# A change to a kernel

A Trainium2 kernel in raw Bass. Each change is traced through the code before it is run; then its result is given, and at the end why.

## The inputs

From the reference program:

~~~python
D_MODEL = 1024
BATCH = 1
SEQ = 512
DEPTH = 1
DEC_BATCH = 8
DEC_SEQ = 4
PAST_LEN = 512
PAGE_SIZE = 128
HEAD_DIM = 64
ATTN_PATTERNS = ((128, 1), (512, 4), (2048, 16))
N_ATTN_GROUPS = len(ATTN_PATTERNS)
HEADS_PER_GROUP = 4
N_HEADS = N_ATTN_GROUPS * HEADS_PER_GROUP
ATTN_WIDTH = N_HEADS * HEAD_DIM
ATTN_MIX_WIDTH = HEADS_PER_GROUP * HEAD_DIM
ROT_DIM = HEAD_DIM // 4
ROPE_THETA = 500000.0
CONV_CH = D_MODEL // 2
CONV_WIDTH = 31
N_BRANCHES = 2
IN_WIDTH = 3 * ATTN_WIDTH + 2 * CONV_CH + N_BRANCHES * D_MODEL
N_EXPERT_GROUPS = 4
EXPERTS_PER_GROUP = 8
N_EXPERTS = N_EXPERT_GROUPS * EXPERTS_PER_GROUP
TOP_K = 2
D_EXPERT = D_MODEL // 2
MOE_BLOCK = 128
DN_ALPHA = (2 * DEPTH) ** 0.25
DN_BETA = (8 * DEPTH) ** -0.25
LN_EPS = 1e-5
SCALE = HEAD_DIM ** -0.5
NEG_INF = -1e30
kernel_name = "dilated_conv_hier_moe_decoder_step"
~~~

The reference program's inputs, by name, type and shape:

~~~text
x_prompt: float32 [1, 512, 1024]
x_sample: float32 [8, 4, 1024]
cache_kv_w128: float32 [1, 8, 128, 2, 4, 64]
cache_kv_w512: float32 [1, 8, 512, 2, 4, 64]
cache_kv_w2048: float32 [1, 8, 512, 2, 4, 64]
state_conv: float32 [1, 8, 30, 512]
w_in: float32 [1, 1024, 5376]
b_in: float32 [1, 5376]
w_dw: float32 [1, 31, 512]
b_dw: float32 [1, 512]
conv_ln_g: float32 [1, 512]
conv_ln_b: float32 [1, 512]
w_conv_out: float32 [1, 512, 1024]
b_conv_out: float32 [1, 1024]
w_attn_out: float32 [1, 256, 1024]
w_o: float32 [1, 1024, 1024]
ln1_g: float32 [1, 1024]
ln1_b: float32 [1, 1024]
w_router_group: float32 [1, 1024, 4]
b_router_group: float32 [1, 4]
w_router_expert: float32 [1, 1024, 32]
b_router_expert: float32 [1, 32]
w_expert_gate: float32 [1, 32, 1024, 512]
w_expert_up: float32 [1, 32, 1024, 512]
w_expert_down: float32 [1, 32, 512, 1024]
ln2_g: float32 [1, 1024]
ln2_b: float32 [1, 1024]
~~~

## The kernel

This version passes the check below. Parts that the changes do not touch are left out, as marked.

~~~python
from contextlib import ExitStack
import numpy as np
import concourse.bass as bass
from concourse import mybir
from concourse.alu_op_type import AluOpType as ALU
F32 = mybir.dt.float32
F32R = mybir.dt.float32r
BF16 = mybir.dt.bfloat16
I32 = mybir.dt.int32
ACT = mybir.ActivationFunctionType
AX_X = mybir.AxisListType.X
P = 128
D = 1024
KD = D // P
SEQ, NB, NT = 512, 8, 4
NS = NB * NT
N = SEQ + NS
HALF = N // 2
# ... lines 19 to 25 left out
HEADS, HD = 4, 64
WIN = (128, 512, 2048)
PAST = 512
ALPHA = 2 ** 0.25
EPS = 1e-5
SCALE = HD ** -0.5
NEG = -1e30
NGRP, NPER = 4, 8
NE = NGRP * NPER
FE = 512
KF = FE // P
BLK = 96
OVER = (2 * N) // BLK
NBLK = NE + OVER
LEVELS = (N - 1) // BLK
SLOTS = 2
CHUNK = 2048
OOB = 1 << 20
TILES = [(t * P, min(P, N - t * P)) for t in range((N + P - 1) // P)]
NTT = len(TILES)
SKEYS = 3 * P + 3 * NS
PKEYS = SEQ + 2 * P
def constants():
    half = HD // 8
# ... lines 50 to 62 left out
    before = np.triu(np.ones((P, P), np.float32), 1)
# ... lines 64 to 78 left out
    token = np.zeros((P, 2, NTT), np.float32)
# ... lines 80 to 89 left out
def build(nc, a, o):
# ... lines 91 to 102 left out
    with ExitStack() as ctx:
        def sb(name, cols, dt=F32, parts=P):
# ... lines 105 to 107 left out
        with nc.sbuf_tensor("region_a", [P, 12288], F32) as ea, nc.sbuf_tensor("region_b", [P, 12288], F32) as eb, nc.sbuf_tensor("z_conv_gates", [P, (MT - V0 - 6) * N], F32) as z2, \
# ... lines 109 to 118 left out
        gidx, rowgate_t = sb("token_rows", NBLK, I32), sb("row_gates", NBLK)
# ... lines 120 to 122 left out
        ps = ctx.enter_context(nc.psum_tensor("ps", [P, 8, 512], F32))
        eye, rot, before = ci[:, 0:P], ci[:, P:2 * P], ci[:, 2 * P:3 * P]
        iota_r = ci[:, 3 * P:3 * P + BLK]
        iota_b = ci[:, 3 * P + BLK:3 * P + BLK + NBLK]
        iota_e = ci[:, 3 * P + BLK + NBLK:3 * P + BLK + NBLK + NE]
        token = ci[:, 3 * P + BLK + NBLK + NE:].rearrange("p (k t) -> p k t", k=2)
# ... lines 129 to 144 left out
        wo = eb[:, 0:KD * D].rearrange("p (k n) -> p k n", k=KD)
# ... lines 146 to 148 left out
        wo_hi = ea_split[:, 0:KD * D].rearrange("p (k n) -> p k n", k=KD)
        wo_lo = eb_split[:, 0:KD * D].rearrange("p (k n) -> p k n", k=KD)
# ... lines 151 to 155 left out
        wco = xt_t[:, 0:CT * D].rearrange("p (k n) -> p k n", k=CT)
# ... lines 157 to 168 left out
        onesb = sb("ones_count", P, BF16)[:, :]
        beforeb = sb("before_count", P, BF16)[:, :]
# ... lines 171 to 179 left out
        wrv = sc[:, 2 * D:2 * D + KD * 36].rearrange("p (k n) -> p k n", k=KD)
        br = sb("b_router", 36)[:, :]
        hrow = z2[:, 0:2048].rearrange("p (s d) -> p s d", s=2)
        xrow = vt_t[:, 0:2 * D].rearrange("p (s d) -> p s d", s=2)
        g1row, b1row = sc[:, 0:D], sc[:, D:2 * D]
        hcol = xt_t[:, 3 * D:4 * D].rearrange("p (k n) -> p k n", k=KD)
        def ln_cols(first, width=1):
            return [small[:, 18 * q + first:18 * q + first + width] for q in range(2)]
        stats, mv, var_e, sd, rs, nmr = ln_cols(0, 12), ln_cols(12, 2), ln_cols(14), ln_cols(15), ln_cols(16), ln_cols(17)
        logits = sb("logits", NTT * 36)
        lg = logits[:, :].rearrange("p (t c) -> p t c", c=36)
        gates = sb("gate_weights", NTT * 2)
        gw = gates[:, :].rearrange("p (k t) -> p k t", k=2)
        mb = sb("choices", NTT * NE, BF16)[:, :].rearrange("p (t e) -> p t e", e=NE)
        at_col = [0]
        def route(*dims):
            n, c = int(np.prod(dims)), at_col[0]
            at_col[0] += n
            names = "abc"[:len(dims)]
            v = vt_t[:, c:c + n]
# ... lines 200 to 215 stand in the diff
            keep_col[0] += n
            names = "abc"[:len(dims)]
            v = wa_t[:, c:c + n]
            return v if len(dims) == 1 else v.rearrange(f"p ({' '.join(names)}) -> p {' '.join(names)}",
                                                        **{names[i]: dims[i] for i in range(1, len(dims))})
        oh, prod, ohg = keep(2, NTT, NE), keep(2, NTT, NE), keep(2, NTT, NE)
        rk, ok, qk, pen = (keep(2, NTT) for _ in range(4))
        cnt, nov, ovst, ovend, ovf = keep(NE), keep(NE), keep(NE), keep(2, NE), keep(OVER + 1)
        ov_le, ohb = keep(OVER, NE), keep(NK, 2, OVER)
        tab_ov = keep(2, OVER)
        ohr_ov = at_t[:, 0:NK * BLK].rearrange("p (i r) -> p i r", r=BLK)
# ... lines 227 to 231 left out
        xg = [xt_t[0:BLK, s * D:(s + 1) * D] for s in range(SLOTS)]
        yo = [vt_t[0:BLK, s * D:(s + 1) * D] for s in range(SLOTS)]
        ecols = [[sc_split[:, s * 1536 + h * 768:s * 1536 + (h + 1) * 768].rearrange("p (k c) -> p k c", k=KD) for h in range(2)]
                 for s in range(SLOTS)]
        act_g, hid = xt_t[0:BLK, 2 * D:2 * D + FE], xt_t[0:BLK, 2 * D + FE:3 * D]
        hcols = [xt_split[:, 3 * D + h * 384:3 * D + (h + 1) * 384].rearrange("p (k c) -> p k c", k=KF) for h in range(2)]
# ... lines 238 to 256 left out
        dve_chain, pool_steps, sp_steps = sem("dve_chain"), sem("pool_steps"), sem("sp_steps")
# ... lines 258 to 276 left out
        xrow_loaded = [sem(f"xrow_loaded{s}") for s in range(2)]
        rows1_loaded, wr_loaded = sem("rows1_loaded"), sem("wr_loaded")
        y_ps, y_used, hvar, hsd, hdone = (
            sem(x) for x in ("y_ps", "y_used", "hvar", "hsd", "hdone"))
        h_stored = [sem(f"h_stored{s}") for s in range(2)]
        ht_ps, ht_sb, lg_ps, lg_sb = sem("ht_ps"), sem("ht_sb"), sem("lg_ps"), sem("lg_sb")
        rmax, rexp, mset, cnt_ps, sel_set, idx_ps, idx_set = (
            sem(x) for x in ("rmax", "rexp", "mset", "cnt_ps", "sel_set", "idx_ps", "idx_set"))
# ... lines 285 to 321 left out
        def _(sp_e):
            def store_rows():
# ... lines 324 to 333 left out
                for g, dst in enumerate((kv0s, kv1s, kv2s)):
                    w = dst.shape[2]
                    for t in range(NT):
                        sp_e.dma_start(dst[0, :, w - NT + t].rearrange("b two h e -> b (two h e)"),
                                       skv[t:NS:NT, g].rearrange("p two c -> p (two c)")).then_inc(stored, 16)
            def load_x(h):
                half = slice(4 * h * N, 4 * (h + 1) * N)
                sp_e.dma_start(xt_t[:, half], a["x_columns"][:, half]).then_inc(x_loaded[h], 16)
            def load_pair(j, pair):
                sp_e.dma_start(wring[:, j % 2].rearrange("p k n -> p (k n)"), w_pairs[pair]).then_inc(win_loaded[j % 2], 16)
            def copy_batch(b):
                for g, dst in enumerate((kv0s, kv1s, kv2s)):
                    w = caches[g].shape[1]
                    keep = dst.shape[2] - NT
                    src = caches[g][bass.ds(b, 1), w - keep:w].rearrange("o s two h e -> (o s two h e)").rearrange("(c f) -> c f", c=32)
                    sp_e.dma_start(dst[0, bass.ds(b, 1), 0:keep].rearrange("o s two h e -> (o s two h e)").rearrange("(c f) -> c f", c=32), src).then_inc(copied, 16)
# ... lines 350 to 385 left out
            load_gu(0, "u", GU_PLACE["u"][0])
            for t in range(NTT):
                c0, n = TILES[t]
                if t == 0:
                    sp_e.dma_start(g1row, a["ln1_g"][0].partition_broadcast(P)).then_inc(rows1_loaded, 16)
                    sp_e.dma_start(b1row, a["ln1_b"][0].partition_broadcast(P)).then_inc(rows1_loaded, 16)
                    sp_e.dma_start(wrv[:, :, 0:4], a["w_router_group"][0].rearrange("(k p) n -> p k n", p=P)).then_inc(wr_loaded, 16)
                    sp_e.dma_start(wrv[:, :, 4:36], a["w_router_expert"][0].rearrange("(k p) n -> p k n", p=P)).then_inc(wr_loaded, 16)
                if t >= 2:
# ... lines 395 to 401 stand in the diff
            load_down(1, DN_PLACE[1])
            sp_e.wait_ge(g_ps, 1)
            load_gu(2, "g", GU_PLACE["g"][0])
            sp_e.wait_ge(u_ps2, 1)
            load_gu(2, "u", GU_PLACE["u"][0])
            def turn(e, odd):
                sp_e.wait_ge(g_ps, e - 1)
                load_gu(e, "g", GU_PLACE["g"][odd])
                sp_e.wait_ge(dn_ps, e - 2)
# ... lines 411 to 422 left out
            sp_e.wait_ge(idx_set, 1)
# ... lines 424 to 426 left out
            with sp_e.If(count > 0):
                with sp_e.Fori(0, count) as i:
                    e = sp_e.value_load(over_i[0:1, bass.ds(i, 1)], min_val=0, max_val=NE - 1)
                    for n, src in enumerate((wg_d, wu_d)):
# ... lines 431 to 436 left out
            for t, (c0, n) in enumerate(TILES):
                sp_e.dma_start(fh[t][0:n], y_dram[c0:c0 + n]).then_inc(fin_loaded[t], 16)
            for t, (c0, n) in enumerate(TILES):
# ... lines 440 to 444 left out
        def _(pe):
            def project(n, s, c, whole=True):
                pe.wait_ge(tile_free, n + 1)
                for half in range(2):
                    cols = slice(half * HALF, (half + 1) * HALF)
                    out, tile = ps[:, 2 * c + half, 0:HALF], slice(c * P, (c + 1) * P)
                    for k in range(KD):
                        if whole:
                            last = pe.matmul(out, wring[:, s, k, tile], xt[:, k, cols], start=k == 0, stop=k == KD - 1)
                            continue
                        pe.matmul(out, w_hi[:, s, k, tile], x_hi[:, k, cols], start=k == 0, stop=False)
                        pe.matmul(out, w_hi[:, s, k, tile], x_lo[:, k, cols], start=False, stop=False)
                        last = pe.matmul(out, w_lo[:, s, k, tile], x_hi[:, k, cols], start=False, stop=k == KD - 1)
# ... lines 458 to 476 left out
            def gate_quarter(q):
                u = q // 2
                t, half, j = u // 2, u % 2, 13 + u // 4
# ... lines 480 to 529 left out
            def cached_keys(i):
# ... lines 531 to 535 left out
                for tile in range(6):
                    g = (0, 1, 1, 1, 1, 2)[tile]
                    q = qbd[:, 2 * g + hp, b * NT:(b + 1) * NT, :].rearrange("p t j -> p (t j)")
                    c0 = g * P + hp * 64 + b * 8
                    if g == 1:
                        t = tile - 1
                        q, c0, w = q[:, 2 * t:2 * t + 2], c0 + 2 * t, 2
# ... lines 543 to 659 left out
            pe.wait_ge(wco_loaded, 16)
            pe.wait_ge(wa_loaded, 16)
            for m in range(KD):
                s = 4 * (m % 2)
                if m >= 2:
                    pe.wait_ge(br_used, m - 1)
                for half in range(2):
                    cols = slice(half * HALF, (half + 1) * HALF)
                    for k in range(CT):
                        pe.matmul(ps[:, s + half, 0:HALF], wco[:, k, m * P:(m + 1) * P], acc[:, k, cols], start=k == 0, stop=k == CT - 1)
# ... lines 670 to 694 stand in the diff
                        pe.matmul(out, ga_hi[:, k, c0:c0 + n], wo_lo[:, k, cols], start=False, stop=False)
                        last = pe.matmul(out, ga_lo[:, k, c0:c0 + n], wo_hi[:, k, cols], start=False, stop=k == KD - 1)
                return last
            pe.wait_ge(br_used, KD - 1)
            for k in range(KD - 2):
                if k % 2 == 0:
                    pe.wait_ge(w_split, SPLIT + k // 2 + 1)
                pe.wait_ge(x_split, 2 + k + 1)
                for t in range(2):
                    rows_out(t, [k])
            pe.wait_ge(w_split, SPLIT + 4)
# ... lines 706 to 736 stand in the diff
            last.then_inc(idx_ps, 1)
            def turn_rows(src):
                for k in range(KD):
                    last = pe.transpose(ps[:, k // 4, (k % 4) * P:(k % 4) * P + BLK], src[:, k:D:KD], eye[0:BLK, 0:BLK])
                return last
            def columns(e, s, rounds):
                pe.wait_ge(gathered[s], 16 * rounds)
                turn_rows(xg[s]).then_inc(xgt_ps, 1)
            def rows_of(e, s, w, bank, done, between):
# ... lines 746 to 756 left out
                last.then_inc(done, 1)
# ... lines 758 to 762 left out
            def down(e, s, place, high, between):
# ... lines 764 to 768 left out
                for c in range(2):
# ... lines 770 to 772 left out
                    for k in range(2 * c, 2 * c + 2):
                        for half in range(2):
                            out, cols = ps[0:BLK, 6 + half, :], slice(half * 512, (half + 1) * 512)
                            pe.matmul(out, hh[:, k, :], hi[:, k, cols], start=k == 0, stop=False)
                            pe.matmul(out, hh[:, k, :], lo[:, k, cols], start=False, stop=False)
                            last = pe.matmul(out, hl[:, k, :], hi[:, k, cols], start=False, stop=k == KF - 1)
# ... lines 779 to 787 left out
            pe.wait_ge(idx_set, 1)
# ... lines 789 to 804 left out
            last.then_inc(idx_ps, 1)
# ... lines 806 to 826 left out
        def _(ac):
            ac.dma_start(colb[:, :], a["columns"]).then_inc(columns_loaded, 16)
            ac.sem_inc(tile_free, 2)
            for h in range(2):
                ac.wait_ge(x_loaded[h], 16)
                ac.copy(x_hi[:, 4 * h:4 * h + 4, :], xt[:, 4 * h:4 * h + 4, :]).then_inc(x_high, 1)
# ... lines 833 to 836 left out
            ac.dma_start(br[:, 0:4], a["b_router_group"][0].partition_broadcast(P)).then_inc(br_loaded, 16)
            ac.dma_start(br[:, 4:36], a["b_router_expert"][0].partition_broadcast(P)).then_inc(br_loaded, 16)
# ... lines 839 to 843 left out
            def high(s, c, first_use):
# ... lines 845 to 847 left out
                ac.copy(w_hi[:, s, :, tile], wring[:, s, :, tile]).then_inc(w_high, 1)
# ... lines 849 to 864 left out
            def gate_unit(u):
                t, half = divmod(u, 2)
# ... lines 867 to 869 left out
            def conv_rows(_):
                ac.wait_ge(u_ps, 1)
                ac.copy(urow_p[0:PAD, :], ps[0:PAD, 6, :])
                ac.copy(urow_s[0:NS, :], ps[0:NS, 7, :]).then_inc(u_sb, 1)
            def key_rows(m):
# ... lines 875 to 877 left out
                g, c0 = m // 2, (m % 2) * 2
                if m < 2:
                    ac.copy(krow[0:32, m % 2], ps[0:32, 6 + m % 2, :].rearrange("p (r c) -> p r c", r=4)).then_inc(k_sb, 1)
                    dst = kv0p[0, 0].rearrange("(p r) two h e -> p r two (h e)", r=4)[:, :, 0, c0 * HD:c0 * HD + P]
                    src = krow[0:32, m % 2]
                else:
                    ac.copy(krow[:, m % 2], ps[:, 6 + m % 2, :].rearrange("p (r c) -> p r c", r=4)).then_inc(k_sb, 1)
# ... lines 885 to 904 left out
            def conv_silu(_):
# ... lines 906 to 908 left out
            def attend(i):
# ... lines 910 to 913 left out
                if 1 <= i <= 16:
# ... lines 915 to 918 left out
                    ac.copy(prt[:, j % 2, 3:6, :], ps[:, 5, 0:3 * P].rearrange("p (m k) -> p m k", m=3)).then_inc(pt_act, 1)
# ... lines 920 to 932 left out
            for j in range(4):
                ac.copy(wo_hi[:, 2 * j:2 * j + 2, :], wo[:, 2 * j:2 * j + 2, :]).then_inc(w_high, 1)
            for m in range(KD):
                ac.wait_ge(merged, m + 1)
                ac.copy(ga_hi[:, m, :], ga[:, m, :]).then_inc(x_high, 1)
            def columns_out(t):
                c1, n1 = TILES[t]
                ac.wait_ge(ht_ps, t + 1)
                if t >= 1:
                    ac.wait_ge(lg_ps, t)
                ac.copy(hcol[:, :, 0:n1], ps[:, 4:6, :].rearrange("p b (k c) -> p (b k) c", k=4)[:, :, 0:n1]).then_inc(ht_sb, 1)
            def root(t):
                n = TILES[t][1]
                ac.wait_ge(hvar, t + 1)
                ac.activation(sd[t % 2][0:n], var_e[t % 2][0:n], ACT.Sqrt).then_inc(hsd, 1)
            root(0)
            root(1)
            columns_out(0)
            columns_out(1)
            for t in range(2, NTT):
                root(t)
                columns_out(t)
            def split_high(w, e, c, place, rounds, done):
                if c == 0:
                    ac.wait_ge(raw_loaded[place], 16 * rounds)
                    if done is not None:
# ... lines 959 to 965 stand in the diff
                for c in range(2):
                    split_high(w, 0, c, GU_PLACE[w][0], 1, None)
            ac.wait_ge(rmax, 1)
# ... lines 969 to 978 stand in the diff
            def hidden_high(e, place=hcols):
                ac.wait_ge(hid_ps_set, e + 1)
                ac.copy(place[0], hid_ps).then_inc(ht_high, 1)
            def rows_back(e, s, rounds):
                ac.wait_ge(dn_ps, e + 1)
                if rounds is not None:
                    ac.wait_ge(scattered[s], 16 * rounds)
                col = slice(e, e + 1) if isinstance(e, int) else bass.ds(e, 1)
                ac.activation(yo[s].rearrange("p (h n) -> p h n", h=2), ps[0:BLK, 6:8, :], ACT.Identity, scale=rowgate[:, col]).then_inc(yo_sb, 1)
# ... lines 988 to 1023 left out
            for c in range(2):
                if c == 0:
                    ac.wait_ge(raw_loaded[DN_PLACE[1]], 16 * (NE // 2))
                part = slice(c * CHUNK, (c + 1) * CHUNK)
                ac.copy(high_part["g"][:, part], raw[DN_PLACE[1]][:, part]).then_inc(high_set["d"], 1)
# ... lines 1029 to 1031 left out
            ac.wait_ge(idx_set, 1)
# ... lines 1033 to 1042 left out
            for t, (c0, n) in enumerate(TILES):
                ac.wait_ge(hvar, NTT + t + 1)
                ac.activation(sd[t % 2][0:n], var_e[t % 2][0:n], ACT.Sqrt).then_inc(hsd, 1)
        @block.vector
        def _(ve):
            chain = [0]
            def link(ins):
                chain[0] += 1
                ins.then_inc(dve_chain, 1)
                ve.wait_ge(dve_chain, chain[0])
            for h in range(2):
                ve.wait_ge(x_high, h + 1)
                ve.tensor_tensor(x_lo[:, 4 * h:4 * h + 4, :], xt[:, 4 * h:4 * h + 4, :], x_hi[:, 4 * h:4 * h + 4, :].bitcast(F32),
                                 ALU.subtract).then_inc(x_split, 1)
# ... lines 1057 to 1077 left out
            for c, dst, win in conv_parts():
                ve.tensor_scalar(dst, win(0), wdw_c[:, c:c + 1], bdw_c[:, c:c + 1], ALU.mult, ALU.add).then_inc(conv_step, 1)
            with ve.Fori(1, TAPS) as k:
                for j, (c, dst, win) in enumerate(conv_parts()):
                    ve.wait_ge(conv_step, 8 * k + j - 7)
                    ve.scalar_tensor_tensor(dst, win(k), wdw_c[:, bass.ds(k * CT + c, 1)], dst, ALU.mult, ALU.add).then_inc(conv_step, 1)
# ... lines 1084 to 1086 left out
            def rotate(m):
# ... lines 1088 to 1090 left out
                ve.tensor_tensor(v2(rtmp[:, m % 2, :]), ps[:, 2 + 2 * (m % 2):4 + 2 * (m % 2), 0:HALF], v2(sin), ALU.mult).then_inc(rot_used, 1)
                link(ve.tensor_tensor(zqkv[:, m, :], zqkv[:, m, :], cos, ALU.mult))
                ve.wait_ge(rot_used, m + 1)
                ve.tensor_tensor(zqkv[:, m, :], zqkv[:, m, :], rtmp[:, m % 2, :], ALU.add).then_inc(rotated, 1)
# ... lines 1095 to 1107 left out
            def sample_turn(_):
# ... lines 1109 to 1111 left out
                ve.tensor_scalar(nmx_s, nmx_s, -SCALE, None, ALU.mult).then_inc(smax, 1)
                ve.wait_ge(sprob, 1)
                link(ve.reciprocal(rinv_s, l_s))
                ve.tensor_scalar(sp, sp, rinv_s, None, ALU.mult).then_inc(spn, 1)
# ... lines 1116 to 1127 left out
            def conv_mean(_):
# ... lines 1129 to 1131 left out
                for half, q0, q1 in ((0, 0, HALF // 4), (1, HALF // 4, P)):
                    n = 4 * (q1 - q0)
                    for c in range(CT):
                        ve.tensor_tensor(by_time[:, c, q0:q1, :], acc[:, c, 4 * q0:4 * q1].rearrange("p (q r) -> p q r", r=4),
                                         ps[:, 2 + half, 0:n].rearrange("p (q r) -> p q r", r=4), ALU.subtract).then_inc(cen_sb, 1)
                ve.tensor_tensor(cen[:, :, SEQ:N], acc[:, :, SEQ:N], ps[:, 3, HALF - NS:HALF].unsqueeze(1).broadcast_to([P, CT, NS]),
                                 ALU.subtract).then_inc(cen_sb, 1)
            def conv_var(_):
                ve.wait_ge(var_ps, 1)
                ve.tensor_scalar(rstd_c, rstd_c, EPS, None, ALU.add).then_inc(veps, 1)
            def conv_root(_):
# ... lines 1143 to 1145 left out
                ve.tensor_tensor(cen.rearrange("p c (h n) -> p c h n", h=2), cen.rearrange("p c (h n) -> p c h n", h=2),
                                 rstd_c.unsqueeze(1).broadcast_to([P, CT, 2, HALF]), ALU.mult).then_inc(cnorm, 1)
            def mask_max(i):
# ... lines 1149 to 1156 left out
                link(ve.tensor_tensor_reduce(prob[:, s, 0:SEQ], sv[:, 0:SEQ], pmask[:, r * SEQ:(r + 1) * SEQ], 1.0, -3e38,
                                             ALU.add, ALU.max, pmx[:, 0:1]))
                link(ve.tensor_tensor_reduce(prob[:, s, SEQ:PKEYS], sv[:, SEQ:PKEYS], pmask[:, 4 * SEQ:4 * SEQ + 2 * P], 1.0, pmx[:, 0:1],
                                             ALU.add, ALU.max, pmx[:, 1:2]))
                ve.tensor_scalar(nmx_p[:, i:i + 1], pmx[:, 1:2], -SCALE, None, ALU.mult).then_inc(pmax, 1)
            def normalise(i):
                ve.wait_ge(pexp, i + 1)
                link(ve.reciprocal(rinv[:, i % 4:i % 4 + 1], l_p[:, i:i + 1]))
                ve.tensor_scalar(prob[:, i % 2, :], prob[:, i % 2, :], rinv[:, i % 4:i % 4 + 1], None, ALU.mult).then_inc(pnorm, 1)
            def columns(q):
                ve.wait_ge(pv_ps, 4 * q + 4)
                for hh in range(2):
                    rows = slice(64 * hh, 64 * hh + 64)
# ... lines 1170 to 1187 left out
            for kind, i, _ in steps:
# ... lines 1189 to 1191 left out
            def merged_low(m):
                ve.wait_ge(x_high, 2 + m + 1)
                ve.tensor_tensor(ga_lo[:, m, :], ga[:, m, :], ga_hi[:, m, :].bitcast(F32), ALU.subtract).then_inc(x_split, 1)
            for m in range(KD):
# ... lines 1196 to 1198 left out
                ve.scalar_tensor_tensor(v2(gc[:, m, :]), ps[:, s:s + 2, 0:HALF], bco_c[:, m:m + 1], v2(gc[:, m, :]), ALU.add, ALU.mult)
                ve.tensor_tensor(v2(ga[:, m, :]), ps[:, s + 2:s + 4, 0:HALF], v2(ga[:, m, :]), ALU.mult).then_inc(br_used, 1)
                if m >= 3 and m < 7:
                    j = m - 3
                    ve.wait_ge(w_high, SPLIT + j + 1)
                    two = slice(2 * j, 2 * j + 2)
                    ve.tensor_tensor(wo_lo[:, two, :], wo[:, two, :], wo_hi[:, two, :].bitcast(F32), ALU.subtract).then_inc(w_split, 1)
                if m >= 2:
                    merged_low(m - 2)
            merged_low(KD - 2)
            merged_low(KD - 1)
            def statistics(rows, s, n, done, eps):
                for half in range(2):
                    st = ve.bn_stats(stats[s][0:n, 6 * half:6 * half + 6], rows[:, half * 512:(half + 1) * 512])
# ... lines 1213 to 1300 stand in the diff
                link(ve.tensor_copy(ovend[:, 0, :], nov))
            def over_sums():
                cur = 0
                for sh in (1, 2, 4, 8, 16):
                    ve.tensor_copy(ovend[:, 1 - cur, 0:sh], ovend[:, cur, 0:sh])
                    link(ve.tensor_tensor(ovend[:, 1 - cur, sh:NE], ovend[:, cur, sh:NE], ovend[:, cur, 0:NE - sh], ALU.add))
                    cur = 1 - cur
                link(ve.tensor_tensor(ovst, ovend[:, 1, :], nov, ALU.subtract))
            oe = ovend[:, 1, :]
            def over_levels():
                link(ve.tensor_scalar(qk, rk, float(BLK), None, ALU.is_ge))
                for j in range(2, LEVELS + 1):
                    link(ve.scalar_tensor_tensor(qk, rk, float(j * BLK), qk, ALU.is_ge, ALU.add))
                link(ve.tensor_scalar(pen, qk, 0.5, -1e6, ALU.is_lt, ALU.mult))
                link(ve.scalar_tensor_tensor(rk, qk, -float(BLK), rk, ALU.mult, ALU.add))
                link(ve.tensor_tensor(rk, rk, pen, ALU.add))
            def over_blocks():
                link(ve.tensor_tensor(prod, oh, ovst.unsqueeze(1).unsqueeze(1).broadcast_to([P, 2, NTT, NE]), ALU.mult))
                link(ve.tensor_reduce(ok, prod, AX_X, ALU.add))
                link(ve.scalar_tensor_tensor(ok, qk, float(NE - 1), ok, ALU.add, ALU.add))
            okf, rkf = (x.rearrange("p k t -> p (k t)") for x in (ok, rk))
            B3 = [P, NK, OVER]
            def over_rows(k):
                ve.tensor_tensor(ohr_ov[:, k * NTT:(k + 1) * NTT, :], iota_r.unsqueeze(1).broadcast_to(R5),
                                 rk[:, k, :].unsqueeze(2).to_broadcast(R5), ALU.is_equal)
            def over_places():
                link(ve.tensor_tensor(ohb[:, :, 0, :], iota_b[:, NE:NBLK].unsqueeze(1).broadcast_to(B3),
                                      okf.unsqueeze(2).to_broadcast(B3), ALU.is_equal))
                link(ve.tensor_tensor(ohb[:, :, 1, :], ohb[:, :, 0, :], gw.rearrange("p k t -> p (k t)").unsqueeze(2).to_broadcast(B3), ALU.mult))
                for k in range(2):
                    rows = slice(k * NTT, (k + 1) * NTT)
                    link(ve.tensor_tensor(ohb[:, rows, 0, :], ohb[:, rows, 0, :], token[:, 0, :].unsqueeze(2).to_broadcast([P, NTT, OVER]), ALU.mult))
            def over_experts():
                link(ve.tensor_tensor(ov_le, oe.unsqueeze(1).broadcast_to([P, OVER, NE]),
                                      iota_b[:, 0:OVER].unsqueeze(2).to_broadcast([P, OVER, NE]), ALU.is_le))
                link(ve.tensor_reduce(ovf[:, 0:OVER], ov_le, AX_X, ALU.add))
                link(ve.tensor_scalar(ovf[:, 0:OVER], ovf[:, 0:OVER], float(NE - 1), None, ALU.min))
                link(ve.tensor_copy(ovf[:, OVER:OVER + 1], oe[:, NE - 1:NE]))
                ve.tensor_copy(over_i[:, :], ovf).then_inc(over_set, 1)
            def over_listed():
                ve.wait_ge(idx_ps, 3)
                number, spare = tab_ov[0:BLK, 0, :], tab_ov[0:BLK, 1, :]
                link(ve.tensor_copy(number, ps[0:BLK, 5, 0:OVER]))
                ve.tensor_scalar(rowgate[:, NE:NBLK], ps[0:BLK, 5, OVER:2 * OVER], 1.0 / ALPHA, None, ALU.mult)
                link(rows_listed(number, spare, gidx[0:BLK, NE:NBLK]))
                ve.nop().then_inc(over_set, 1)
            def split_low(w, e, c, place, high=None):
                ve.wait_ge(high_set[w], 2 * e + c + 1)
                part = slice(c * CHUNK, (c + 1) * CHUNK)
                ve.tensor_tensor(low_part[place][:, part], raw[place][:, part], high_part[high or w][:, part].bitcast(F32),
                                 ALU.subtract).then_inc(low_set[w], 1)
            def columns_low(e, s):
                ve.wait_ge(xgt_high, e + 1)
                ve.tensor_tensor(ecols[s][1], rows_ps, ecols[s][0].bitcast(F32), ALU.subtract).then_inc(xgt_sb, 1)
            def hidden_low(e, place=hcols):
                ve.wait_ge(ht_high, e + 1)
                ve.tensor_tensor(place[1], hid_ps, place[0].bitcast(F32), ALU.subtract).then_inc(ht_low, 1)
            def multiply(e):
                ve.wait_ge(u_ps2, e + 1)
                ve.wait_ge(gact_sb, e + 1)
                ve.tensor_tensor(hid, ps[0:BLK, 3, :], act_g, ALU.mult).then_inc(hact_sb, 1)
# ... lines 1362 to 1378 left out
            ve.wait_ge(idx_ps, 2)
# ... lines 1380 to 1411 left out
            with ve.If(count > 0):
                with ve.Fori(0, count) as i:
                    ve.wait_ge(xgt_ps, i + NE + 1)
                    ve.tensor_copy(xgt, rows_ps).then_inc(xgt_sb, 1)
                    for f in range(KF):
                        ve.wait_ge(gact_sb, KF * i + NE + f + 1)
                        ve.tensor_tensor(hact[:, f, :], ps[:, 4, 0:BLK], gact[:, f, :], ALU.mult).then_inc(hact_sb, 1)
            ve.wait_ge(rows2_loaded, 32)
            for t, (c0, n) in enumerate(TILES):
                s, hs = t % 2, fh[t][0:n]
# ... lines 1422 to 1426 left out
                ve.scalar_tensor_tensor(hs, hs, rs[s][0:n], b2row[0:n], ALU.mult, ALU.add).then_inc(fdone, 1)
        @block.gpsimd
        def _(po):
# ... lines 1430 to 1435 left out
            po.tensor_copy(beforeb[:, :], before).then_inc(pads_set, 1)
            def low(n, s, c):
# ... lines 1438 to 1440 left out
                po.tensor_tensor(w_lo[:, s, :, tile], wring[:, s, :, tile], w_hi[:, s, :, tile].bitcast(F32), ALU.subtract).then_inc(w_split, 1)
# ... lines 1442 to 1462 left out
            for m in range(KD):
                po.wait_ge(br_used, m + 1)
                po.tensor_tensor(ga[:, m, :], ga[:, m, :], gc[:, m, :], ALU.add).then_inc(merged, 1)
            po.memset(xt_t[:, 0:SLOTS * D], 0.0).then_inc(xg_zero, 1)
            for t, (c0, n) in enumerate(TILES):
                po.wait_ge(hdone, t + 1)
                for rows in (h_dram, y_dram):
                    po.dma_start(rows[c0:c0 + n], hrow[0:n, t % 2, :]).then_inc(h_stored[t % 2], 16)
            po.wait_ge(idx_set, 1)
            po.wait_ge(h_stored[0], 96)
            po.wait_ge(h_stored[1], 64)
            def gather(s, col, done, copied_sem, value):
# ... lines 1475 to 1477 left out
                else:
                    po.tensor_copy(index, gidx[0:BLK, col]).then_inc(copied_sem, 1)
                    po.wait_ge(copied_sem, value)
                po.sem_inc(pool_steps, 1)
                po.indirect_dma_start(out=xg[s], out_offset=None, in_=h_dram,
                                      in_offset=bass.IndirectOffsetOnAxis(ap=index, axis=0),
                                      bounds_check=N - 1, oob_is_err=False).then_inc(done, 16)
            def scatter(s, col, done, copied_sem, value):
# ... lines 1486 to 1488 left out
                else:
                    po.tensor_copy(index, gidx[0:BLK, col]).then_inc(copied_sem, 1)
                    po.wait_ge(copied_sem, value)
                po.sem_inc(pool_steps, 1)
                po.indirect_dma_start(out=y_dram, out_offset=bass.IndirectOffsetOnAxis(ap=index, axis=0),
                                      in_=yo[s], in_offset=None, bounds_check=N - 1, oob_is_err=False, compute_op=ALU.add).then_inc(done, 16)
# ... lines 1495 to 1549 left out
def laid_out(inputs):
# ... lines 1551 to 1555 left out
    tiles = []
    for two in range(2):
# ... lines 1558 to 1564 left out
    tiles = np.concatenate(tiles)
# ... lines 1566 to 1582 left out
~~~

## The check

Each version is built for the chip and then run in the instruction-level simulator with its race detector on. The run must end, and the outputs must be finite and agree with the reference within bounds. A version can fail by a data race, a semaphore race, a deadlock, NaN or inf, wrong values, a read of memory that it has not written, or a refusal by the build. The simulator fills memory that was never written with NaN and refuses most reads of bytes that still belong to an earlier tile. The race detector takes semaphore waits and drains, with what follows from them, as order. Queue order serves between TensorE's matmuls and transposes, except in the row-tile case below; on another engine it does not order a compute instruction's write after an earlier compute instruction's read, whatever the distance. It also counts as data races, when nothing orders them, two engines on one PSUM bank and 32-partition quadrant, reads included; two matmuls from different row tiles of one tiling mode into one bank and quadrant; and two Pool instructions in which different Q7 cores both read or both write the same 16 partitions, the cores being counted from each operand's start partition. A wait on an engine's compute instruction covers its earlier compute instructions. Most reads of SBUF or PSUM bytes last written under another tensor's name are refused, padding included.

## Change 1, to the kernel above

~~~diff
--- before.py
+++ after.py
@@ -200,16 +200,17 @@
             return v if len(dims) == 1 else v.rearrange(f"p ({' '.join(names)}) -> p {' '.join(names)}",
                                                         **{names[i]: dims[i] for i in range(1, len(dims))})
         NK = 2 * NTT
-        ohr, ohr_f = route(NK * BLK // 2).bitcast(BF16).rearrange("p (i r) -> p i r", r=BLK), route(NK, BLK)
-        oht = route(NK * NE).bitcast(BF16).rearrange("p (i two e) -> p i two e", two=2, e=NE)
+        ohr_f, ohn = route(NK, BLK), route(2, NTT, NE)
         route(2048 - at_col[0])
-        emf, rt32, io32 = route(NTT * NE), route(NTT, NE), route(NTT, NE)
+        emf, rt32, io32 = route(NTT * NE), route(NTT, NE), route(NE)
         em = emf.rearrange("p (t e) -> p t e", e=NE)
         em4 = emf.rearrange("p (t g e) -> p t g e", g=NGRP, e=NPER)
-        rt_a4, rt_b4, rt_c4, rt_g3, io4 = (route(NTT, NGRP) for _ in range(5))
+        rt_b4, rt_c4, rt_g3 = (route(NTT, NGRP) for _ in range(3))
+        io4 = route(NGRP)
         v12, e12 = route(2, NTT), route(2, NTT)
         m1, i1, rt_d = route(NTT), route(NTT), route(NTT)
-        tabf = route(2, NE)
+        spare_row = route(NE)
+        COUNT_BANK = [3] * (NTT - 1) + [7]
         keep_col = [0]
         def keep(*dims):
             n, c = int(np.prod(dims)), keep_col[0]
@@ -395,7 +396,7 @@
                     sp_e.wait_ge(y_used, t - 1)
                 src = x_p[:, t, :] if t < 4 else x_s
                 sp_e.dma_start(xrow[0:n, t % 2, :], src).then_inc(xrow_loaded[t % 2], 16)
-            sp_e.wait_ge(y_ps, NTT)
+            sp_e.wait_ge(y_ps, NTT + 1)
             load_gu(1, "g", GU_PLACE["g"][1])
             load_down(0, DN_PLACE[0])
             load_gu(1, "u", GU_PLACE["u"][1])
@@ -670,25 +671,39 @@
                     for k in range(2):
                         last = pe.matmul(ps[:, s + 2 + half, 0:HALF], wa[:, k, m * P:(m + 1) * P], at[:, k, cols], start=k == 0, stop=k == 1)
                 last.then_inc(br_ps, 1)
-            def router(t):
+            def turn_tile(t):
                 c0, n = TILES[t]
-                if t == 0:
-                    pe.wait_ge(wr_loaded, 32)
                 pe.wait_ge(hdone, t + 1)
                 if t >= 1:
                     pe.wait_ge(ht_sb, t)
                 for k in range(KD):
                     last = pe.transpose(ps[:, 4 + k // 4, (k % 4) * P:(k % 4) * P + n], hrow[0:n, t % 2, k * P:(k + 1) * P], eye[0:n, 0:n])
                 last.then_inc(ht_ps, 1)
+            def logit_tile(t):
+                n = TILES[t][1]
+                if t == 0:
+                    pe.wait_ge(wr_loaded, 32)
                 pe.wait_ge(ht_sb, t + 1)
                 if t >= 2:
                     pe.wait_ge(lg_sb, t - 1)
                 for k in range(KD):
                     last = pe.matmul(ps[0:n, 6 + t % 2, 0:36], hcol[:, k, 0:n], wrv[:, k, :], start=k == 0, stop=k == KD - 1)
                 last.then_inc(lg_ps, 1)
-            def rows_out(t, ks):
+            def counts(t):
+                n = TILES[t][1]
+                out = ps[:, COUNT_BANK[t], t * NE:(t + 1) * NE]
+                for u in range(t):
+                    pe.matmul(out, onesb, mb[:, u, :], start=u == 0, stop=False)
+                return pe.matmul(out, beforeb[0:n, :], mb[0:n, t, :], start=t == 0, stop=True)
+            def listed(t):
+                n = TILES[t][1]
+                for k in range(2):
+                    last = pe.matmul(ps[0:BLK, 2, 0:NE], ohr_f[0:n, k * NTT + t, :], ohn[0:n, k, t, :],
+                                     start=t == 0 and k == 0, stop=t == NTT - 1 and k == 1)
+                return last
+            def rows_out(t, ks, halves=(0, 1)):
                 c0, n = TILES[t]
-                for half in range(2):
+                for half in halves:
                     out, cols = ps[0:n, 2 * (t % 2) + half, :], slice(half * 512, (half + 1) * 512)
                     for k in ks:
                         pe.matmul(out, ga_hi[:, k, c0:c0 + n], wo_hi[:, k, cols], start=k == 0, stop=False)
@@ -706,31 +721,43 @@
             pe.wait_ge(x_split, 2 + KD)
             for t in range(2):
                 rows_out(t, range(KD - 2, KD)).then_inc(y_ps, 1)
-            for t in range(2, NTT):
-                pe.wait_ge(y_used, t - 1)
-                rows_out(t, range(KD)).then_inc(y_ps, 1)
-                if t == 2:
-                    router(0)
-                router(t - 1)
-            router(NTT - 1)
-            pe.wait_ge(mset, 1)
+            pe.wait_ge(y_used, 1)
+            rows_out(2, range(KD), [0])
+            turn_tile(0)
+            rows_out(2, range(KD), [1]).then_inc(y_ps, 1)
+            logit_tile(0)
+            turn_tile(1)
+            pe.wait_ge(y_used, 2)
+            rows_out(3, range(KD), [0])
+            logit_tile(1)
+            turn_tile(2)
+            rows_out(3, range(KD), [1]).then_inc(y_ps, 1)
+            logit_tile(2)
+            pe.wait_ge(y_used, 3)
+            rows_out(4, range(KD), [0]).then_inc(y_ps, 1)
+            turn_tile(3)
+            rows_out(4, range(4), [1])
+            logit_tile(3)
+            rows_out(4, range(4, KD), [1]).then_inc(y_ps, 1)
+            pe.wait_ge(y_used, 4)
+            pe.wait_ge(mset, NTT - 1)
+            for t in range(NTT - 1):
+                last = counts(t)
+            last.then_inc(cnt_ps, 1)
+            turn_tile(4)
+            logit_tile(4)
+            pe.wait_ge(sel_set, 1)
+            for t in range(NTT - 1):
+                listed(t)
+            pe.wait_ge(mset, NTT)
+            counts(4).then_inc(cnt_ps, 1)
             for t, (c0, n) in enumerate(TILES):
-                for u in range(t):
-                    pe.matmul(ps[:, 0, t * NE:(t + 1) * NE], onesb, mb[:, u, :], start=u == 0, stop=False)
-                last = pe.matmul(ps[:, 0, t * NE:(t + 1) * NE], beforeb[0:n, :], mb[0:n, t, :], start=t == 0, stop=True)
+                last = pe.matmul(ps[:, 3, NTT * NE:(NTT + 1) * NE], onesb[0:n, :], mb[0:n, t, :], start=t == 0, stop=t == NTT - 1)
             last.then_inc(cnt_ps, 1)
-            for t, (c0, n) in enumerate(TILES):
-                last = pe.matmul(ps[:, 1, 0:NE], onesb[0:n, :], mb[0:n, t, :], start=t == 0, stop=t == NTT - 1)
-            last.then_inc(cnt_ps, 1)
-            for i in range(NK):
-                if i % NTT == 0:
-                    pe.wait_ge(sel_set, i // NTT + 1)
-                n = TILES[i % NTT][1]
-                last = pe.matmul(ps[0:BLK, 2, 0:2 * NE], ohr[0:n, i, :], oht[0:n, i, :, :].rearrange("p two e -> p (two e)"),
-                                 start=i == 0, stop=i == NK - 1)
-            last.then_inc(idx_ps, 1)
+            pe.wait_ge(sel_set, 2)
+            listed(4).then_inc(idx_ps, 1)
             pe.wait_ge(sel_set, 3)
-            pe.wait_ge(rexp, 4)
+            pe.wait_ge(rexp, 3)
             for i in range(NK):
                 n = TILES[i % NTT][1]
                 last = pe.matmul(ps[0:BLK, 3, 0:NE], ohr_f[0:n, i, :], ohg[0:n, i // NTT, i % NTT, :], start=i == 0, stop=i == NK - 1)
@@ -959,7 +986,7 @@
                         ac.wait_ge(done, e)
                 part = slice(c * CHUNK, (c + 1) * CHUNK)
                 ac.copy(high_part[w][:, part], raw[place][:, part]).then_inc(high_set[w], 1)
-            ac.wait_ge(y_ps, NTT)
+            ac.wait_ge(y_ps, NTT + 1)
             for s in range(2):
                 ac.wait_ge(krow_stored[s], 16 * 3)
             for w in "gu":
@@ -969,10 +996,8 @@
             ac.activation(rt_g3, rt_g3, ACT.Exp).then_inc(rexp, 1)
             ac.wait_ge(rmax, 2)
             ac.activation(rt_d, rt_d, ACT.Exp).then_inc(rexp, 1)
-            ac.wait_ge(cnt_ps, 2)
-            ac.copy(cnt, ps[:, 1, 0:NE]).then_inc(rexp, 1)
-            ac.wait_ge(sel_set, 2)
-            ac.copy(ohr_f, ohr).then_inc(rexp, 1)
+            ac.wait_ge(cnt_ps, 3)
+            ac.copy(cnt, ps[:, 3, NTT * NE:(NTT + 1) * NE]).then_inc(rexp, 1)
             def columns_high(e, s):
                 ac.wait_ge(xgt_ps, e + 1)
                 ac.copy(ecols[s][0], rows_ps).then_inc(xgt_high, 1)
@@ -1213,88 +1238,105 @@
                 link(st)
                 link(ve.bn_aggr(mv[s][0:n], stats[s][0:n, :]))
                 ve.tensor_scalar(var_e[s][0:n], mv[s][0:n, 1:2], eps, None, ALU.add).then_inc(done, 1)
-            S4, S32 = [P, NTT, NGRP], [P, NTT, NE]
             ve.wait_ge(ci_loaded, 16)
-            ve.tensor_scalar(io4, iota_e[:, 0:4].unsqueeze(1).broadcast_to(S4), -64.0, None, ALU.add)
-            link(ve.tensor_scalar(io32, iota_e.unsqueeze(1).broadcast_to(S32), -64.0, None, ALU.add))
+            ve.tensor_scalar(io4, iota_e[:, 0:4], -64.0, None, ALU.add)
+            link(ve.tensor_scalar(io32, iota_e, -64.0, None, ALU.add))
             ve.wait_ge(rows1_loaded, 32)
             ve.wait_ge(br_loaded, 32)
-            def logits_out(t):
-                n = TILES[t][1]
-                ve.wait_ge(lg_ps, t + 1)
-                ve.tensor_tensor(lg[0:n, t, :], ps[0:n, 6 + t % 2, 0:36], br[0:n], ALU.add).then_inc(lg_sb, 1)
-            for t, (c0, n) in enumerate(TILES):
+            L4, L32 = lg[:, :, 0:4], lg[:, :, 4:36]
+            def bc(x, shape):
+                return x.to_broadcast(shape)
+            def norm_tile(t):
+                c0, n = TILES[t]
                 s = t % 2
-                ve.wait_ge(y_ps, t + 1)
-                ve.wait_ge(xrow_loaded[s], 16 * (t // 2 + 1))
-                if t >= 2:
-                    ve.wait_ge(h_stored[s], 32 * (t // 2))
-                    ve.wait_ge(ht_ps, t - 1)
                 hs = hrow[0:n, s, :]
-                ve.scalar_tensor_tensor(hs.rearrange("p (h n) -> p h n", h=2), xrow[0:n, s, :].rearrange("p (h n) -> p h n", h=2), ALPHA,
-                                        ps[0:n, 2 * s:2 * s + 2, :], ALU.mult, ALU.add).then_inc(y_used, 1)
-                ve.wait_ge(y_used, t + 1)
-                statistics(hrow[0:n, s, :], s, n, hvar, EPS)
+                parts = 2 if t == NTT - 1 else 1
+                width = D // parts
+                for part in range(parts):
+                    ve.wait_ge(y_ps, t + part + 1)
+                    if part == 0:
+                        ve.wait_ge(xrow_loaded[s], 16 * (t // 2 + 1))
+                        if t >= 2:
+                            ve.wait_ge(h_stored[s], 32 * (t // 2))
+                            ve.wait_ge(ht_ps, t - 1)
+                    cols, banks = slice(part * width, (part + 1) * width), slice(2 * s + part, 2 * s + part + 2 // parts)
+                    ve.scalar_tensor_tensor(hs[:, cols].rearrange("p (h n) -> p h n", n=512), xrow[0:n, s, cols].rearrange("p (h n) -> p h n", n=512),
+                                            ALPHA, ps[0:n, banks, :], ALU.mult, ALU.add).then_inc(y_used, 1)
+                    ve.wait_ge(y_used, t + part + 1)
+                    for half in range(part * 2 // parts, (part + 1) * 2 // parts):
+                        st = ve.bn_stats(stats[s][0:n, 6 * half:6 * half + 6], hs[:, half * 512:(half + 1) * 512])
+                    if part == 0 and parts == 2:
+                        link(st)
+                        route_tile(NTT - 2)
+                link(st)
+                link(ve.bn_aggr(mv[s][0:n], stats[s][0:n, :]))
+                ve.tensor_scalar(var_e[s][0:n], mv[s][0:n, 1:2], EPS, None, ALU.add).then_inc(hvar, 1)
                 link(ve.scalar_tensor_tensor(hs, hs, mv[s][0:n, 0:1], g1row[0:n], ALU.subtract, ALU.mult))
                 ve.wait_ge(hsd, t + 1)
                 link(ve.reciprocal(rs[s][0:n], sd[s][0:n]))
                 ve.scalar_tensor_tensor(hs, hs, rs[s][0:n], b1row[0:n], ALU.mult, ALU.add).then_inc(hdone, 1)
-                if t >= 2:
-                    logits_out(t - 2)
-            logits_out(NTT - 2)
-            logits_out(NTT - 1)
-            ve.wait_ge(lg_sb, NTT)
-            def bc(x, shape):
-                return x.to_broadcast(shape)
-            L4, L32 = lg[:, :, 0:4], lg[:, :, 4:36]
-            link(ve.tensor_reduce(m1, L4, AX_X, ALU.max))
-            link(ve.tensor_tensor(rt_a4, L4, bc(m1.unsqueeze(2), S4), ALU.is_equal))
-            link(ve.tensor_tensor(rt_c4, io4, rt_a4, ALU.mult))
-            link(ve.tensor_reduce(i1, rt_c4, AX_X, ALU.min))
-            link(ve.tensor_tensor(rt_a4, io4, bc(i1.unsqueeze(2), S4), ALU.is_equal))
-            link(ve.tensor_scalar(rt_b4, rt_a4, -1.0, 1e30, ALU.add, ALU.mult))
-            link(ve.tensor_tensor(em4, L32.rearrange("p t (g e) -> p t g e", g=NGRP),
-                                  bc(rt_b4.unsqueeze(3), [P, NTT, NGRP, NPER]), ALU.add))
-            for k in range(2):
-                link(ve.tensor_reduce(v12[:, k, :], em, AX_X, ALU.max))
-                link(ve.tensor_tensor(rt32, em, bc(v12[:, k, :].unsqueeze(2), S32), ALU.is_equal))
-                link(ve.tensor_tensor(rt32, rt32, io32, ALU.mult))
-                link(ve.tensor_reduce(e12[:, k, :], rt32, AX_X, ALU.min))
-                link(ve.tensor_tensor(oh[:, k], io32, bc(e12[:, k, :].unsqueeze(2), S32), ALU.is_equal))
-                if k == 0:
-                    link(ve.scalar_tensor_tensor(em, oh[:, 0], -3e38, em, ALU.mult, ALU.add))
-            ve.tensor_tensor(mb, oh[:, 0], oh[:, 1], ALU.add).then_inc(mset, 1)
-            ve.tensor_tensor(rt_g3, L4, bc(m1.unsqueeze(2), S4), ALU.subtract).then_inc(rmax, 1)
-            ve.tensor_tensor(rt_d, v12[:, 1, :], v12[:, 0, :], ALU.subtract).then_inc(rmax, 1)
-            ohi = oh.rearrange("p k t e -> p (k t) e")
-            ve.tensor_scalar(oht[:, :, 0, :], ohi, token[:, 0, 0:1], None, ALU.mult)
-            for k in range(2):
-                link(ve.tensor_tensor(oht[:, k * NTT:(k + 1) * NTT, 1, :], oh[:, k], bc(token[:, 1, :].unsqueeze(2), S32), ALU.mult))
-            ve.wait_ge(cnt_ps, 1)
-            link(ve.tensor_tensor(prod, oh, ps[:, 0, 0:NTT * NE].rearrange("p (t e) -> p t e", e=NE).unsqueeze(1)
-                                  .broadcast_to([P, 2, NTT, NE]), ALU.mult))
-            link(ve.tensor_reduce(rk, prod, AX_X, ALU.add))
-            R5 = [P, NTT, BLK]
-            for k in range(2):
-                ve.tensor_tensor(ohr[:, k * NTT:(k + 1) * NTT, :], iota_r.unsqueeze(1).broadcast_to(R5),
-                                 rk[:, k, :].unsqueeze(2).to_broadcast(R5), ALU.is_equal).then_inc(sel_set, 1)
-            ve.wait_ge(rexp, 1)
-            link(ve.tensor_reduce(i1, rt_g3, AX_X, ALU.add))
-            ve.wait_ge(rexp, 2)
-            link(ve.scalar_tensor_tensor(m1, rt_d, 1.0, i1, ALU.add, ALU.mult))
-            link(ve.reciprocal(gw[:, 0, :], m1))
-            ve.tensor_tensor(gw[:, 1, :], gw[:, 0, :], rt_d, ALU.mult)
+            def route_tile(t):
+                n = TILES[t][1]
+                ve.wait_ge(lg_ps, t + 1)
+                ve.tensor_tensor(lg[0:n, t, :], ps[0:n, 6 + t % 2, 0:36], br[0:n], ALU.add).then_inc(lg_sb, 1)
+                ve.wait_ge(lg_sb, t + 1)
+                one = slice(t, t + 1)
+                link(ve.tensor_reduce(m1[:, one], L4[:, t, :], AX_X, ALU.max))
+                link(ve.scalar_tensor_tensor(rt_c4[:, t, :], L4[:, t, :], m1[:, one], io4, ALU.is_equal, ALU.mult))
+                link(ve.tensor_reduce(i1[:, one], rt_c4[:, t, :], AX_X, ALU.min))
+                link(ve.tensor_scalar(rt_b4[:, t, :], io4, i1[:, one], -1e30, ALU.not_equal, ALU.mult))
+                link(ve.tensor_tensor(em4[:, t], L32[:, t, :].rearrange("p (g e) -> p g e", g=NGRP),
+                                      bc(rt_b4[:, t, :].unsqueeze(2), [P, NGRP, NPER]), ALU.add))
+                for k in range(2):
+                    v, e = v12[:, k, one], e12[:, k, one]
+                    link(ve.tensor_reduce(v, em[:, t, :], AX_X, ALU.max))
+                    link(ve.scalar_tensor_tensor(rt32[:, t, :], em[:, t, :], v, io32, ALU.is_equal, ALU.mult))
+                    link(ve.tensor_reduce(e, rt32[:, t, :], AX_X, ALU.min))
+                    if k == 0:
+                        link(ve.tensor_scalar(oh[:, 0, t, :], io32, e, None, ALU.is_equal))
+                        link(ve.scalar_tensor_tensor(em[:, t, :], oh[:, 0, t, :], -3e38, em[:, t, :], ALU.mult, ALU.add))
+                ve.scalar_tensor_tensor(mb[:, t, :], io32, e12[:, 1, one], oh[:, 0, t, :], ALU.is_equal, ALU.add).then_inc(mset, 1)
+                link(ve.tensor_scalar(oh[:, 1, t, :], io32, e12[:, 1, one], None, ALU.is_equal))
+            def rank_tiles(a, b, done):
+                tiles, n = slice(a, b), b - a
+                link(ve.tensor_tensor(ohn[:, :, tiles, :], oh[:, :, tiles, :],
+                                      token[:, 0, tiles].unsqueeze(1).unsqueeze(3).broadcast_to([P, 2, n, NE]), ALU.mult))
+                ve.wait_ge(cnt_ps, done)
+                link(ve.tensor_tensor(prod[:, :, tiles, :], oh[:, :, tiles, :], ps[:, COUNT_BANK[a], a * NE:b * NE].rearrange("p (t e) -> p t e", e=NE)
+                                      .unsqueeze(1).broadcast_to([P, 2, n, NE]), ALU.mult))
+                link(ve.tensor_reduce(rk[:, :, tiles], prod[:, :, tiles, :], AX_X, ALU.add))
+                for k in range(2):
+                    last = ve.tensor_tensor(ohr_f[:, k * NTT + a:k * NTT + b, :], iota_r.unsqueeze(1).broadcast_to([P, n, BLK]),
+                                            bc(rk[:, k, tiles].unsqueeze(2), [P, n, BLK]), ALU.is_equal)
+                last.then_inc(sel_set, 1)
             def rows_listed(number, spare, dst):
                 link(ve.tensor_scalar(spare, number, 0.5, float(OOB), ALU.is_lt, ALU.mult))
                 return ve.scalar_tensor_tensor(dst, number, -1.0, spare, ALU.add, ALU.add)
+            norm_tile(0)
+            norm_tile(1)
+            norm_tile(2)
+            route_tile(0)
+            route_tile(1)
+            norm_tile(3)
+            route_tile(2)
+            norm_tile(4)
+            rank_tiles(0, NTT - 1, 1)
+            route_tile(4)
+            rank_tiles(NTT - 1, NTT, 2)
             ve.wait_ge(idx_ps, 1)
-            tv, te = tabf[0:BLK, 0, :], tabf[0:BLK, 1, :]
-            link(ve.tensor_copy(te, ps[0:BLK, 2, NE:2 * NE]))
-            link(ve.scalar_tensor_tensor(tv, te, float(P), ps[0:BLK, 2, 0:NE], ALU.mult, ALU.add))
-            rows_listed(tv, te, gidx[0:BLK, 0:NE]).then_inc(idx_set, 1)
+            rows_listed(ps[0:BLK, 2, 0:NE], spare_row[0:BLK], gidx[0:BLK, 0:NE]).then_inc(idx_set, 1)
+            S4, R5 = [P, NTT, NGRP], [P, NTT, BLK]
+            ve.tensor_tensor(rt_g3, L4, bc(m1.unsqueeze(2), S4), ALU.subtract).then_inc(rmax, 1)
+            ve.tensor_tensor(rt_d, v12[:, 1, :], v12[:, 0, :], ALU.subtract).then_inc(rmax, 1)
+            ve.wait_ge(rexp, 1)
+            link(ve.tensor_reduce(m1, rt_g3, AX_X, ALU.add))
+            ve.wait_ge(rexp, 2)
+            link(ve.scalar_tensor_tensor(m1, rt_d, 1.0, m1, ALU.add, ALU.mult))
+            link(ve.reciprocal(gw[:, 0, :], m1))
+            link(ve.tensor_tensor(gw[:, 1, :], gw[:, 0, :], rt_d, ALU.mult))
             ve.tensor_tensor(ohg, oh, gw.unsqueeze(3).to_broadcast([P, 2, NTT, NE]), ALU.mult).then_inc(sel_set, 1)
             def over_counts():
-                ve.wait_ge(rexp, 4)
+                ve.wait_ge(rexp, 3)
                 link(ve.tensor_scalar(nov, cnt, float(BLK), None, ALU.is_gt))
                 for j in range(2, LEVELS + 1):
                     link(ve.scalar_tensor_tensor(nov, cnt, float(j * BLK), nov, ALU.is_gt, ALU.add))
~~~

### Trace

1. Hunks in order.
- 200: `ohr`, `oht`, `rt_a4` and `tabf` go; `ohr_f`, `ohn` now lie in `vt_t`. `io32`, `io4` shrink to one row; `spare_row`, `COUNT_BANK` are new.
- 395 and 959: SP and ACT wait for `y_ps` 6 instead of 5.
- 670: `router` splits into `turn_tile` (banks 4, 5) and `logit_tile` (6, 7). `counts` (3, 7) and `listed` (2) are new; `rows_out` takes halves.
- 706: new PE order, with waits on `y_used`, `mset`, `sel_set`; incs on `y_ps`, `cnt_ps`, `idx_ps`.
- 969: ACT drops the `ohr_f` copy and reads counts from bank 3; `rexp` ends at 3.
- 1213: DVE normalisation and routing run per tile, ranking once for tiles 0 to 3 and once for tile 4.

2. Space. NTT = 5 (four of 128, then 32), NK = 10, BLK = 96, NE = 32. `ohr_f` takes 960 columns and `ohn` 320, so filler `route(2048 - 1280)` is 768. Beyond 2048 the area shrinks. `ohr_f` and `ohn` cover `xrow[:, 0]` and part of slot 1. Are x rows still needed? The last reads are in `norm_tile(4)`, followed by `ve.wait_ge(y_used, t + part + 1)`; `rank_tiles(0, 4, 1)` comes later on DVE. The last load was awaited by `xrow_loaded[0]` 48. Closed. `yo` in the same bytes is written after `dn_ps`, later on PE than its `ohr_f` reads.

3. `oh` and `prod` in `wa_t` are now written at `route_tile(0)`. Does PE still read `wa`? Those matmuls precede `br_ps`, and `lg_ps` 1, awaited by `route_tile(0)`, is later on PE. Closed on the printed uses.

4. `y_ps` increments: tiles 0, 1, 2, 3 give 1 to 4; `rows_out(4, range(KD), [0])` gives 5; the last half gives 6. `norm_tile(4)` awaits 5 then 6; SP and ACT await 6, after every `wo` read. `y_used` gives 1 to 4, then 5 and 6. PE awaits 1 before tile 2 (banks 0, 1), 2 before tile 3 (banks 2, 3), 3 before tile 4 (banks 0, 1). Each names the previous reader of those banks.

5. Does the interleaving deadlock? First trips: DVE finishes tiles 0 and 1 with `hsd` 1 and 2 from `root(0)`, `root(1)`. PE passes `y_used` 1, does half of tile 2, `turn_tile(0)` on `hdone` 1, then `y_ps` 3. ACT's `columns_out(1)` needs `ht_ps` 2 and `lg_ps` 1, supplied by `logit_tile(0)`, `turn_tile(1)`. Then `root(2)` lets `norm_tile(2)` finish.

6. Middle: `turn_tile(2)` needs `hdone` 3 and `ht_sb` 2, both available. `logit_tile(2)` needs `lg_sb` 1, from `route_tile(0)`, which needs only `lg_ps` 1. `norm_tile(3)` needs `y_ps` 4, issued before `logit_tile(2)`, and `hsd` 4 behind `columns_out(2)`, which needs `lg_ps` 2 and `ht_ps` 3. No cycle.

7. Last: PE passes `y_used` 3, gives `y_ps` 5, then `turn_tile(3)` on `hdone` 4 and `logit_tile(3)` on `lg_sb` 2, `ht_sb` 4. DVE is in `norm_tile(4)`; part 0 calls `route_tile(3)`, which needs `lg_ps` 4, already reachable; part 1 needs `y_ps` 6, not behind `mset`. PE then awaits `mset` 4, gives `cnt_ps` 1, and `turn_tile(4)` awaits `hdone` 5, for which ACT's `root(4)` needs only `hvar` 5 after `columns_out(3)`. `rank_tiles(0, 4, 1)` awaits `cnt_ps` 1, before `logit_tile(4)`'s result is needed. `route_tile(4)` gives `mset` 5, PE gives `cnt_ps` 2 and 3, rank 2 gives `sel_set` 2, then `idx_ps` 1. The chain ends.

8. Bank conflicts. `norm_tile(4)` part 0 reads bank 0 while PE writes bank 1: `banks` is slice(0, 1), then slice(1, 2). Counts for tiles 0 to 3 go to bank 3, last read by tile 3's normalisation; `pe.wait_ge(y_used, 4)` closes it. While DVE reads bank 3, PE works in 4, 5, 6, then blocks on `sel_set` 1. `counts(4)` writes bank 7, whose logits of tile 3 were read before `mset` 4. Totals return to bank 3 after `sel_set` 1, while rank 2 reads bank 7. Does ACT's count copy meet the gate matmul in bank 3? `pe.wait_ge(rexp, 3)` follows the copy. DVE reads bank 2 in `rows_listed` only after `idx_ps` 1, and PE's next write is behind `sel_set` 3, incremented later on DVE.

9. Accumulation. The Trainium skill's PSUM page says a first matmul clears written bits over the bank and touched quadrants, not data. In bank 3 each `counts(t)` group closes before the next starts, so data stand. The totals form one group after those. Bank 2's `listed` group stays open across `counts(4)` and the totals, which lie in banks 7 and 3. Tile 4's second half stays open in bank 1 across bank 7 logits. None loses bits.

10. DVE hazards. `io4` is unlinked, but the linked `io32` wait covers it. In `route_tile` each result is linked before use; `mb` reads an `oh[:, 0, t]` settled by the following links. `rt32[:, t]` is rewritten after the linked minimum. In `norm_tile`, the first `bn_stats` of tile 4 is linked, the second too, before `bn_aggr`. Is `m1` overwritten while `rt_g3` reads it? `ve.wait_ge(rexp, 1)` follows ACT's `rmax` 1, the completion of that read. `hrow` slot reuse is held by `h_stored` and `ht_ps`.

11. PE against DVE during overlap: `listed(0..3)` reads `ohr_f`, `ohn` for tiles 0 to 3 while rank 2 writes tile 4 slices. Columns 4 × 32 to 160 and 288 to 320 of `ohn` are disjoint from those read. Likewise rows 4 and 9 of `ohr_f`.

12. Values. `not_equal` times -1e30 gives 0 in the chosen group and -1e30 elsewhere, as `(eq - 1) * 1e30` did. The equality times negative index then minimum selects the first maximum. Does `token[:, 0]` hold the whole number plus one? Its fill is left out; `over_places` uses it per tile and `over_listed` feeds the sum straight to `rows_listed`, the same use. The matmul operands are `vt_t` columns not bitcast, and each slot sums at most one token.

13. Legality and unwritten bytes. `rows_listed` takes one PSUM input, with `spare_row` in SBUF. All DVE operands start at partition 0. In tile 4 `route_tile` reads rows 32 to 127 of `lg`, as the removed whole-tensor reduction did; the line that fills them is left out. `mb` is used at 0:32 there. `R5` and `S4` are defined before use; no printed line uses `S32`, `ohr`, `oht` or `tabf` any more.

14. No fault found. The riskiest new access is the reuse of bank 3 for counts, totals and gates, closed by `y_used` 4, `sel_set` 1 and `rexp` 3 in turn. Left-out uses of removed names remain a small doubt. The forecast is a pass.

Verdict before the run: it passes the check (chance of passing: 86 in 100).

### Result

The version passed the check. It also gave the right result on a Trainium2 chip.

## Why change 1 passed

A near version failed with a data race:

~~~text
PsumBankConflict: PSUM bank conflict (core 0): DVE READ(ps) and the earlier PE WRITE(ps) both use PSUM bank 3, partitions 0-31, and nothing orders them: the earlier instruction is PE instruction #2447 and engine DVE is only synchronized with PE instructions through #2443.
Prior Instruction I-2481 :  PE Matmult out=[dt.float32@ps_set+1696:[[4096, 128], [1, 32]]] in=[dt.bfloat16@choices_set+96:[[160, 128], [1, 32]], dt.bfloat16@ones_count_set:[[128, 128], [1, 128]]] start_tensor_calc=False stop_tensor_calc=False tile_size=(128, 128) tile_position=(0, 0) 
[cut]
~~~

From that version to this one:

~~~diff
--- before.py
+++ after.py
@@ -211,4 +211,5 @@
         m1, i1, rt_d = route(NTT), route(NTT), route(NTT)
         spare_row = route(NE)
+        COUNT_BANK = [3] * (NTT - 1) + [7]
         keep_col = [0]
         def keep(*dims):
@@ -691,7 +692,8 @@
             def counts(t):
                 n = TILES[t][1]
+                out = ps[:, COUNT_BANK[t], t * NE:(t + 1) * NE]
                 for u in range(t):
-                    pe.matmul(ps[:, 3, t * NE:(t + 1) * NE], onesb, mb[:, u, :], start=u == 0, stop=False)
-                return pe.matmul(ps[:, 3, t * NE:(t + 1) * NE], beforeb[0:n, :], mb[0:n, t, :], start=t == 0, stop=True)
+                    pe.matmul(out, onesb, mb[:, u, :], start=u == 0, stop=False)
+                return pe.matmul(out, beforeb[0:n, :], mb[0:n, t, :], start=t == 0, stop=True)
             def listed(t):
                 n = TILES[t][1]
@@ -1301,5 +1303,5 @@
                                       token[:, 0, tiles].unsqueeze(1).unsqueeze(3).broadcast_to([P, 2, n, NE]), ALU.mult))
                 ve.wait_ge(cnt_ps, done)
-                link(ve.tensor_tensor(prod[:, :, tiles, :], oh[:, :, tiles, :], ps[:, 3, a * NE:b * NE].rearrange("p (t e) -> p t e", e=NE)
+                link(ve.tensor_tensor(prod[:, :, tiles, :], oh[:, :, tiles, :], ps[:, COUNT_BANK[a], a * NE:b * NE].rearrange("p (t e) -> p t e", e=NE)
                                       .unsqueeze(1).broadcast_to([P, 2, n, NE]), ALU.mult))
                 link(ve.tensor_reduce(rk[:, :, tiles], prod[:, :, tiles, :], AX_X, ALU.add))
~~~

The tight place is bank 3 once `counts(4)` has signalled `cnt_ps` 2. PE goes straight on to the five totals matmuls into `ps[:, 3, NTT * NE:(NTT + 1) * NE]`, while DVE, released by the same signal, reads tile 4's counts in `rank_tiles(NTT - 1, NTT, 2)`. No wait separates the two.

`COUNT_BANK = [3] * (NTT - 1) + [7]` keeps them apart: `counts(4)` writes bank 7 and DVE reads it there, while the totals stay in bank 3.

The near version wrote and read those counts in bank 3. Its message fits exactly: offset 1696 is 3 × 512 + 160, the totals' columns, and `choices_set+96` is tile 3. PE instruction #2447 is therefore the fourth totals matmul, and #2443 is likely the last of `counts(4)`, which DVE had awaited. The message names the DVE access only as a read of `ps`; the tile 4 read is likely the one.

The deciding rule, in the check's text and the Trainium skill's PSUM page, goes by bank and quadrant, so disjoint columns do not help.

The remaining uses are ordered. `mset` 4 follows the read of tile 3's logits in bank 7, `sel_set` 1 follows rank 1's read of bank 3, and `rexp` 3 follows ACT's copy before the gate matmul. The near version on a chip: not run.

The trace in hindsight. The forecast was right. Step 8 decided it: "Totals return to bank 3 after `sel_set` 1, while rank 2 reads bank 7" is the exact separation that the near version lacked. One detail is false: step 3 has `prod` written at `route_tile(0)`, which writes `oh` but not `prod`; `prod` is first written in `rank_tiles(0, NTT - 1, 1)`, later on DVE, so that step's conclusion still holds. Step 14 credits bank 3's safety to three waits; the bank change, listed in step 1, is argued against the conflict only in step 8. Steps 12 and 13 rested on left-out lines, the fill of `token` and of rows 32 to 127 of `lg`; step 3 was limited to the printed uses. The pass settles these for the simulator, and the right result on the chip agrees.

To carry over. When a semaphore now releases a PSUM reader before the producer's later matmuls, check which banks those later matmuls write: different columns of the reader's bank and quadrant still conflict unless a wait separates them.
